# A change to a kernel

A Trainium2 kernel in raw Bass. Each change is traced through the code before it is run; then its result is given, and at the end why.

## The inputs

From the reference program:

~~~python
D_MODEL = 2048
BATCH = 1
SEQ = 256
DEPTH = 1
CHUNK = 64
D_MIX = D_MODEL
D_LRU = D_MIX // 2
N_LRU_HEADS = 8
LRU_HEAD_DIM = D_LRU // N_LRU_HEADS
D_SC = D_MIX - D_LRU
N_SC_GROUPS = 16
SC_GROUP_DIM = D_SC // N_SC_GROUPS
LRU_CONV_W = 4
SC_CONV_W = 3
RG_C = 8.0
D_FF = 5632
EPS = 1e-6
D_IN = 2 * D_LRU + 3 * D_SC
kernel_name = "hybrid_rglru_shortconv_macaron_block"
_drawn_inputs = setup_inputs
def setup_inputs(seed: int = 0) -> dict:
    key = jax.random.key(seed)
    ks = jax.random.split(key, 32)
    f32 = jnp.float32
    def nrm(k, shape, fan_in):
        return jax.random.normal(k, shape, f32) * (fan_in ** -0.5)
    def gain(k, shape):
        return 1.0 + 0.05 * jax.random.normal(k, shape, f32)
    L = DEPTH
    u = jax.random.uniform(ks[20], (L, D_LRU), f32, 0.9, 0.999)
    a0 = u ** (1.0 / RG_C)
    lam = jnp.log(a0) - jnp.log1p(-a0)
    return {
        "x": jax.random.normal(ks[0], (BATCH, SEQ, D_MODEL), f32),
        "ffn1_pre_g": gain(ks[1], (L, D_MODEL)),
        "ffn1_w_gate": nrm(ks[2], (L, D_MODEL, D_FF), D_MODEL),
        "ffn1_w_up": nrm(ks[3], (L, D_MODEL, D_FF), D_MODEL),
        "ffn1_w_down": nrm(ks[4], (L, D_FF, D_MODEL), D_FF),
        "ffn1_post_g": gain(ks[5], (L, D_MODEL)),
        "mix_pre_g": gain(ks[6], (L, D_MODEL)),
        "w_in": nrm(ks[7], (L, D_MODEL, D_IN), D_MODEL),
        "lru_conv_w": nrm(ks[8], (L, LRU_CONV_W, D_LRU), LRU_CONV_W),
        "lru_conv_b": 0.01 * jax.random.normal(ks[9], (L, D_LRU), f32),
        "lru_w_r": nrm(ks[10], (L, N_LRU_HEADS, LRU_HEAD_DIM, LRU_HEAD_DIM), LRU_HEAD_DIM),
        "lru_b_r": 0.01 * jax.random.normal(ks[11], (L, N_LRU_HEADS, LRU_HEAD_DIM), f32),
        "lru_w_i": nrm(ks[12], (L, N_LRU_HEADS, LRU_HEAD_DIM, LRU_HEAD_DIM), LRU_HEAD_DIM),
        "lru_b_i": 0.01 * jax.random.normal(ks[13], (L, N_LRU_HEADS, LRU_HEAD_DIM), f32),
        "lru_lambda": lam,
        "sc_conv_w": nrm(ks[14], (L, SC_CONV_W, D_SC), SC_CONV_W),
        "w_out": nrm(ks[15], (L, D_MIX, D_MODEL), D_MIX),
        "mix_post_g": gain(ks[16], (L, D_MODEL)),
        "ffn2_pre_g": gain(ks[17], (L, D_MODEL)),
        "ffn2_w_gate": nrm(ks[18], (L, D_MODEL, D_FF), D_MODEL),
        "ffn2_w_up": nrm(ks[19], (L, D_MODEL, D_FF), D_MODEL),
        "ffn2_w_down": nrm(ks[21], (L, D_FF, D_MODEL), D_FF),
        "ffn2_post_g": gain(ks[22], (L, D_MODEL)),
    }
def setup_inputs(seed=0):
    import zlib
    import numpy as np
    out = dict(_drawn_inputs(seed))
    spreads = {}
    factors = {'lru_conv_b': 3.309, 'lru_b_r': 64.0, 'lru_b_i': 52.549, 'ffn2_post_g': 3.577}
    for name, (base, spread) in spreads.items():
        noise = np.random.default_rng([zlib.crc32(name.encode()), seed]).standard_normal(out[name].shape)
        drawn = base * np.exp(spread * noise) if base else spread * noise
        out[name] = __import__('jax').numpy.asarray(drawn.astype(out[name].dtype))
    for name, factor in factors.items():
        out[name] = (out[name] * factor).astype(out[name].dtype)
    return out
~~~

## The kernel

This version passes the check below. Parts that the changes do not touch are left out, as marked.

~~~python
import concourse.bass as bass
from concourse import mybir
from contextlib import ExitStack
P = 128
TOK = 2
W = 512
GK = 2
SLOTS = 4
EPS = 1e-6
def hybrid_block_kernel(nc, x, f1_pre, f1_wg, f1_wu, f1_wd, f1_post, mix_pre, w_in, conv_w, conv_b,
                        w_r, b_r, w_i, b_i, lam, sc_w, w_out, mix_post, f2_pre, f2_wg, f2_wu, f2_wd,
                        f2_post, out):
# ... lines 13 to 22 left out
    MC = W // P
# ... lines 24 to 26 left out
    GP, GF = KD // GK, KF // GK
# ... lines 28 to 36 left out
    before, uses, last_use, count = [], [], [None] * SLOTS, [0] * SLOTS
# ... lines 38 to 107 left out
    with ctx:
# ... lines 109 to 164 left out
        t_hi = [over("t_hi0", [P, 3, W], f32r, resid_at + 4 * TOK * D),
                over("t_hi1", [P, 3, W], f32r, region_at + 4 * KF * T + 4 * (KF - 2 * MC) * T)]
# ... lines 167 to 199 left out
        xc, o = at("xc", [P, MC, T], o)
        rr, o = at("rr", [P, MC, T], o)
        ii, o = at("ii", [P, MC, T], o)
        gl0, o = at("gl0", [P, MC, T], o)
        gl1, o = at("gl1", [P, MC, T], o)
        xpad, o = at("xpad", [P, MC, pad + T], o)
        assert o <= 4 * KF * T
        o = 4 * KF * T + 4 * KD * T
        aa, o = at("aa", [P, MC, T], o)
        bb, o = at("bb", [P, MC, T], o)
        cc, o = at("cc", [P, MC, T], o)
        yc, o = at("yc", [P, MC, T], o)
        yy, o = at("yy", [P, MC, T], o)
        w_ri, o = at("w_ri", [P, 2, HEADS, P], o)
        gl = (gl0, gl1)
        ps = ctx.enter_context(nc.psum_tensor("ps", [P, 8 * W], f32))
        XP, HD = 4, 6
        def bank(n, width=W, start=0):
# ... lines 218 to 243 left out
        blk_hi = sem("blk_hi")
# ... lines 245 to 300 left out
        def seven(q, p):
            return p in SEVEN[q[1]]
# ... lines 303 to 343 left out
        BLOCKS = [(0, 0), (0, 1), (1, 0), (1, 1), (0, 2), (0, 3), (1, 2), (1, 3)]
        NBLK = len(BLOCKS)
# ... lines 346 to 364 left out
        Z_TAKE = {(q + 2, 0): q for q in range(NZ - 1)}
        del Z_TAKE[8, 0]
        Z_TAKE[8, 3] = 6
        Z_TAKE[NZ, 5] = NZ - 1
        Y_PART = {(6, 6): 0, (8, 0): 1, (8, 5): 2, (NZ, 5): 3}
        block = ctx.enter_context(nc.Block())
        @block.sync
        def _(sync):
            def load(pl, j, src):
                s = pl.slot(j)
                if not pl.first(j):
                    sync.wait_ge(lo_ready, pl.freed(j))
                sync.dma_start(raw[:, s], src).then_inc(raw_full[s], 16)
            def load_gain(g, first=0, end=D):
                sync.dma_start(gpost[:, first:end], g[:, first:end].broadcast_to([P, end - first])).then_inc(gpost_in, 16)
            def load_small_b():
                row = 0
                for a, n in ((mix_pre[0].rearrange("(k p) -> k p", p=P), KD), (f2_pre[0].rearrange("(k p) -> k p", p=P), KD)):
                    sync.dma_start(small_b[row:row + n, :], a).then_inc(small_b_in, 16)
                    row += n
                for a, n in ((conv_w[0].rearrange("t (k p) -> (t k) p", p=P), TAPS_A),
                             (conv_b[0].rearrange("(k p) -> k p", p=P), 1), (b_r[0], 1), (b_i[0], 1),
                             (lam[0].rearrange("(k p) -> k p", p=P), 1),
                             (sc_w[0].rearrange("t (k p) -> (t k) p", p=P), TAPS_B)):
                    sync.dma_start(small_b[row:row + n * HEADS, :], a).then_inc(small_b_in, 16)
                    row += n * HEADS
            def load_chunk(pl, w, c, js):
                for j in js:
                    load(pl, j, w[:, GK * j:GK * j + GK, columns(c)])
            def ffn(f):
                up, down = starts[f"up{f + 1}"], starts[f"down{f + 1}"]
                w_gate, w_up, w_down = ffn_w[f]
                for j in range(GP):
                    load_chunk(Place(up), w_gate, 0, [j])
                    for k in (X_LOADS[j] if f == 0 else ()):
                        t, c = BLOCKS[k]
                        sync.dma_start(resid[:, t, columns(c)], x_v[:, t, columns(c)]).then_inc(x_in[k], 16)
                if f == 0:
                    load_small_b()
                for j in range(GP):
                    load_chunk(Place(up + GP), w_up, 0, [j])
                    if f == 1 and j == 3:
                        sync.wait_ge(resid_new, 2 * NBLK)
                        sync.dma_start(keep, resid[:]).then_inc(resid_kept, 16)
                load_half(f, w_gate, (0, 0))
                with sync.Fori(0, (HALVES - 2) // TURN) as it:
                    for c in range(1, 1 + TURN):
                        load_half(f, (w_gate, w_up)[c % 2], (it, c))
                load_half(f, w_up, (0, HALVES - 1))
                for g in range(NU):
                    if g < 4:
                        sync.wait_ge(unit_used, unit_count(f, (0, HALVES - 1), 4 + g))
                    else:
                        sync.wait_ge(d_used, d_count(f, g - 4))
                    if g == DS[ND - NF_D - 1] + 4:
                        load_gain((f1_post, f2_post)[f], 0, 2 * W)
                    first = 2 * W * (g // GF)
                    k, b = GK * KK[g], d_raw[d_place(g)]
                    if g in DS:
                        sync.dma_start(b[:, B12], w_down[:, k + 1, first + W:first + 2 * W]
                                       ).then_inc(d_b12[pair_sem(f, g)], 16)
                        sync.dma_start(b[:, B21:B22 + 1].rearrange("p n c -> p (n c)"),
                                       w_down[:, k, first:first + 2 * W]).then_inc(d_full[g % 4], 16)
                        sync.dma_start(b[:, B11], w_down[:, k + 1, first:first + W]).then_inc(d_full[g % 4], 16)
                    else:
                        sync.dma_start(b.rearrange("p (k n) c -> p k (n c)", k=GK),
                                       w_down[:, k:k + GK, first:first + 2 * W]).then_inc(d_full[g % 4], 16)
                pl = Place(down)
                for j in range(2 * SLOTS):
                    if j < SLOTS:
                        if j % 2 == 0:
                            sync.wait_ge(d_used, d_count(f, NU - 4 + j // 2))
                        sync.dma_start(raw[:, pl.slot(j)], w_down[:, GK * j:GK * j + GK, columns(2)]
                                       ).then_inc(raw_full[pl.slot(j)], 16)
                    else:
                        load(pl, j, w_down[:, GK * (j - SLOTS):GK * (j - SLOTS) + GK, columns(3)])
                    if j == SLOTS - 1:
                        for t in range(TOK):
                            sync.dma_start(resid[:, t], keep[:, t] if f else x_v[:, t]).then_inc(resid_back, 16)
                        sync.wait_ge(d_used, d_count(f, DS[-1]))
                        load_gain((f1_post, f2_post)[f], 2 * W)
            def load_half(f, w, q):
                it, c = q
                for p in ((2, 0, 1, 3, 4, 5, 6, 7) if c == 0 else range(GP)):
                    if c == 0 and p < 4:
                        old = Place(starts[f"up{f + 1}"])
                        if p < 2:
                            sync.wait_ge(lo_ready, old.count(2 * GP - 3 + 2 * p))
                        elif p == 2:
                            sync.wait_ge(blk_sq, NBLK * (2 * f + 1))
                            if f:
                                sync.wait_ge(resid_kept, 16)
                    first = W + 2 * W * (c // 2)
                    def cols(b, n):
                        return (slice(first + b * W, first + b * W + n * W) if isinstance(it, int)
                                else ds(it * (TURN * W) + (first + b * W), n * W))
                    raw_u = unit(u_raw, p)
                    if seven(q, p):
                        old, r = ((it, c), p - 4) if p >= 4 else ((it, c - 1), p + 4)
                        if old[1] >= 0 and seven(old, r):
                            sync.wait_ge(pair_used, seven_count(f, old, r))
                        elif old[1] >= 0:
                            sync.wait_ge(unit_used, unit_count(f, old, r))
                        sync.dma_start(raw_u[:, B12], w[:, GK * p + 1, cols(1, 1)]).then_inc(pair_raw[p], 16)
                    if q[1] or p >= 4:
                        sync.wait_ge(unit_used, unit_count(f, q, p - 4))
                    if seven(q, p):
                        sync.dma_start(raw_u[:, B21:B22 + 1].rearrange("p n c -> p (n c)"),
                                       w[:, GK * p, cols(0, 2)]).then_inc(unit_raw[p % 4], 16)
                        sync.dma_start(raw_u[:, B11], w[:, GK * p + 1, cols(0, 1)]).then_inc(unit_raw[p % 4], 16)
                    else:
                        sync.dma_start(raw_u.rearrange("p (k n) c -> p k (n c)", k=GK),
                                       w[:, GK * p:GK * p + GK, cols(0, 2)]).then_inc(unit_raw[p % 4], 16)
            HEADS_LOAD = {(1, 4): (0, w_r), (2, 2): (1, w_i)}
            X_LOADS = ((0, 1), (2,), (3,), (4, 5, 6, 7), (), (), (), ())
            ffn(0)
            for q, (kind, jc) in enumerate(Z):
                for j in range(GP):
                    if (q, j) in HEADS_LOAD:
                        m, w = HEADS_LOAD[q, j]
                        sync.wait_ge(w_used, starts["in"])
                        sync.dma_start(w_ri[:, m], w[0].rearrange("h d e -> d h e")).then_inc(heads_in, 16)
                    elif (q, j) == (3, 0):
                        sync.wait_ge(fg_done, TOK * NC)
                        load_gain(mix_post)
                    load_chunk(Place(starts["in"] + GP * q), w_in_v, Z_COL[kind] // W + jc, [j])
            load_chunk(Place(starts["out"]), w_out_v, 0, range(GP))
            with sync.Fori(0, NC - 1) as it:
                load_chunk(Place(starts["out"] + GP, it, GP), w_out_v, it + 1, range(GP))
            ffn(1)
            for n in range(TOK * NC):
                t, c = n // NC, n % NC
                sync.wait_ge(resid_new, 2 * NBLK + n + 1)
                sync.dma_start(out_v[:, t, columns(c)], resid[:, t, columns(c)]).then_inc(stored, 16)
            sync.wait_ge(stored, 16 * TOK * NC)
        @block.gpsimd
        def _(pool):
            pool.memset(power[:], -0.5).then_inc(pool_set, 1)
            pool.memset(ident[:], 0.0).then_inc(pool_set, 1)
            pool.wait_ge(pool_set, 2)
            pool.affine_select(out=ident[:], in_=ident[:], compare_op=ALU.not_equal, fill=1.0, base=0,
                               pattern=[[-1, P]], channel_multiplier=1).then_inc(pool_set, 1)
            def post(d):
                for t in range(TOK):
                    pool.wait_ge(mean_post, TOK * d + t + 1)
                    pool.tensor_tensor(rstd[:, 0, t:t + 1], mean[:, 0, t:t + 1], power[:, 0:1],
                                       ALU.pow).then_inc(rstd_post, 1)
            def splits(r):
                pl = Place(starts[PHASE[r]])
                for j in POOL_SPLITS[r]:
                    pool.wait_ge(hi_ready, pl.count(j))
                    pool.wait_ge(lo_ready, pl.count(j - 1))
                    s = pl.slot(j)
                    pool.tensor_tensor(w_lo[:, s], raw[:, s], w_hi[:, s].bitcast(f32), ALU.subtract
                                       ).then_inc(lo_ready, 1)
            def pre(r):
                pool.wait_ge(mean_pre, r + 1)
                pool.tensor_tensor(rstd[:, 1, :], mean[:, 1, :], power[:], ALU.pow).then_inc(rstd_pre, 1)
            def forms(f):
                for k, (t, c) in enumerate(BLOCKS):
                    pool.wait_ge(blk_lo, NBLK * 2 * f + k + 1)
                    tiles = slice(MC * c, MC * c + MC)
                    pool.tensor_tensor(x32[:, tiles, part(t)], xT_hi[:, tiles, part(t)].bitcast(f32),
                                       xT_lo[:, tiles, part(t)].bitcast(f32), ALU.add).then_inc(x32_done, 1)
                pool.wait_ge(x32_done, NBLK * (f + 1))
                def form(name, p):
                    return xf32[:, FORM[p, name]:FORM_END:6, 1]
                def tile(p, k, t):
                    return x32[:, 2 * p + k:KD:4, part(t)]
                base = NF * f
                pool.tensor_tensor(form("D1", 0), tile(0, 1, 0), tile(0, 1, 1), ALU.subtract).then_inc(form_sum, 1)
                pool.tensor_tensor(xf32[:, FORM[0, "D2"], 1], x32[:, 0, part(0)], x32[:, 0, part(1)], ALU.subtract
                                   ).then_inc(form_sum, 1)
                pool.tensor_tensor(form("D1", 1), tile(1, 1, 0), tile(1, 1, 1), ALU.subtract).then_inc(form_sum, 1)
                pool.tensor_tensor(form("D2", 1), tile(1, 0, 0), tile(1, 0, 1), ALU.subtract).then_inc(form_sum, 1)
                pool.tensor_tensor(form("S1", 0), tile(0, 1, 1), tile(0, 0, 1), ALU.add).then_inc(form_sum, 1)
                pool.wait_ge(form_sum, base + 5)
                pool.tensor_tensor(form("S2", 0), form("S1", 0), tile(0, 1, 0), ALU.subtract).then_inc(form_sum, 1)
                pool.wait_ge(form_sum, base + 6)
                pool.tensor_tensor(form("S4", 0), tile(0, 0, 0), form("S2", 0), ALU.subtract).then_inc(form_sum, 1)
                def one(name):
                    return xf32[:, FORM[3, name], 1]
                pool.tensor_tensor(one("S1"), x32[:, 7, part(1)], x32[:, 6, part(1)], ALU.add).then_inc(form_sum, 1)
                pool.wait_ge(form_sum, base + 8)
                pool.tensor_tensor(one("S2"), one("S1"), x32[:, 7, part(0)], ALU.subtract).then_inc(form_sum, 1)
                pool.wait_ge(form_sum, base + 9)
                pool.tensor_tensor(one("S4"), x32[:, 6, part(0)], one("S2"), ALU.subtract).then_inc(form_sum, 1)
            def pair_sums(f):
                for q in range(HALVES):
                    for p in SEVEN[q]:
                        first = W + 2 * W * (q // 2)
                        pool.wait_ge(pair_raw[p], pair_count(f, (0, q), p))
                        pool.dma_start(unit(u_raw, p)[:, B12], ffn_w[f][q % 2][:, GK * p + 1, first:first + W],
                                       accum_op=ALU.add).then_inc(pair_sum[p], 16)
            def down_pairs(f):
                for g in DS:
                    if u1_by_dve(f, g):
                        continue
                    n, first = pair_sem(f, g), 2 * W * (g // GF)
                    pool.wait_ge(d_b12[n], d_pairs(f, g))
                    pool.dma_start(d_raw[d_place(g)][:, B12], ffn_w[f][2][:, GK * KK[g] + 1, first:first + W],
                                   accum_op=ALU.add).then_inc(d_pair[n], 16)
            forms(0)
            pre(0)
            pair_sums(0)
            down_pairs(0)
            post(0)
            pool.wait_ge(w_used, starts["in"])
            pool.memset(xpad[:, :, 0:pad], 0.0).then_inc(pads_set, 1)
            splits(1)
            pre(1)
            post(1)
            splits(2)
            forms(1)
            pre(2)
            pair_sums(1)
            down_pairs(1)
            post(2)
        @block.scalar
        def _(act):
            sc = nc.scalar
            act.dma_start(small_a[:], f1_pre[0].rearrange("(k p) -> k p", p=P)).then_inc(small_a_in, 16)
            act.wait_ge(pool_set, 1)
            sc.activation(act_g[:, 0, 0:1], power[:, 0:1], ACT.Copy).then_inc(table_in, 1)
            act.wait_ge(table_in, 1)
            def split(pl, j):
                s = pl.slot(j)
                act.wait_ge(raw_full[s], pl.loaded(j))
                if not pl.first(j):
                    act.wait_ge(w_used, pl.freed(j))
                sc.copy(w_hi[:, s], raw[:, s]).then_inc(hi_ready, 1)
            def bank_square(n, t, out=act_g):
                sc.activation(out[:, t], bank(n * 2 + t), ACT.Square,
                              accum_out=sums[:, 0, t, (slice(n, n + 1) if isinstance(n, int) else ds(n, 1))]
                              ).then_inc(sq_done, 1)
            def last_square(d, t):
                if d != 1:
                    act.wait_ge(rest_added, TOK * NC * (d // 2) + 3 * TOK + t + 1)
                elif t == 0:
                    act.wait_ge(tok0_done, 1 + NC)
                else:
                    act.wait_ge(w_used, starts["up2"])
                bank_square(NC - 1, t)
            def block_hi(r, k):
                t, c = BLOCKS[k]
                act.wait_ge(blk_xp, NBLK * r + k + 1)
                for m in range(MC):
                    f = MC * c + m
                    ins = sc.activation(xT_hi[:, f, part(t)], bank(2 * c + t, P, m * P), ACT.Copy,
                                        scale=cst[:, r * KD + f:r * KD + f + 1])
                ins.then_inc(blk_hi, 1)
            def block_squares(r, j):
                for k in (2 * j, 2 * j + 1):
                    t, c = BLOCKS[k]
                    if r:
                        act.wait_ge(resid_new, NBLK * (r - 1) + k + 1)
                    if k or r:
                        act.wait_ge(blk_sq, NBLK * r + k)
                    sc.activation(act_g[:, t], resid[:, t, columns(c)], ACT.Square,
                                  accum_out=sums[:, 1, t, c:c + 1]).then_inc(blk_sq, 1)
            def hand_over(r):
                pl = Place(starts[PHASE[r]])
                act.wait_ge(cst_ready, min(r, 1) + 1)
                for what, n in order(HI_FIRST if r == 0 else HI):
                    if what == "split":
                        split(pl, n)
                    elif what == "hi":
                        block_hi(r, n)
                    else:
                        last_square(r - 1, n)
            def hidden_copy(f, r, src, first, t):
                act.wait_ge(hid_xp, r)
                tiles = slice(first, first + MC) if isinstance(first, int) else ds(first, MC)
                sc.copy(hT32[:, tiles, part(t)], bank(src).rearrange("p (m q) -> p m q", q=P)).then_inc(hT_out, 1)
            def pair_copy(f, q, n, src=XB):
                t, k = n // 2, n % 2
                it, c = q
                i = c // 2 - 1
                r = ROUNDS * f + TOK + 2 * TOK * i + n + 1
                first = MC * (1 + 2 * i + k)
                if not isinstance(it, int):
                    r, first = it * (TURN * TOK) + r, it * (TURN * MC) + first
                hidden_copy(f, r, src, first, t)
            def form_hi_of(f, *ns):
                for n in ns:
                    act.wait_ge(form_sum, NF * f + n + 1)
                    sc.copy(xf[:, FORMS[n], 0], xf32[:, FORMS[n], 1]).then_inc(form_hi, 1)
            FORMS_AT = {GP + 5: (0, 1), GP + 6: (2,), GP + 7: (3,)}
            def first_chunks(f):
                pl = Place(starts[f"up{f + 1}"])
                for j in range(GP, 2 * GP):
                    if j < GP + 4:
                        block_squares(2 * f, j - GP)
                    if f == 0 and j == GP + 6:
                        act.wait_ge(lam_neg, 1)
                        sc.activation(soft[:, 1], soft[:, 0], ACT.Sigmoid).then_inc(lam_sig, 1)
                    split(pl, j)
                    form_hi_of(f, *FORMS_AT.get(j, ()))
                half_hi(f, (0, 0), 0)
                form_hi_of(f, 4, 5, 6)
                act.wait_ge(w_used, pl.count(GP - 1))
                act.wait_ge(rstd_pre, 1 + 2 * f)
                for t in range(TOK):
                    sc.activation(act_g[:, t], bank(t), ACT.Silu, scale=rstd[:, 1, t:t + 1]).then_inc(silu_done, 1)
                half_hi(f, (0, 0), 1)
            def half_hi(f, q, p):
                act.wait_ge(unit_raw[p % 4], raw_count(f, q, p))
                if q[1] == 0 and p < 2:
                    act.wait_ge(w_used, Place(starts[f"up{f + 1}"]).count(2 * GP - 3 + 2 * p))
                if seven(q, p):
                    act.wait_ge(pair_sum[p], pair_count(f, q, p))
                sc.copy(unit(u_hi, p), unit(u_raw, p)).then_inc(unit_hi, 1)
            def sums_hi(f, q, p):
                u = seven_sem(q, p)
                if seven_place(q, p) > 1:
                    act.wait_ge(unit_used, two_back(f, q, p))
                act.wait_ge(sums_done, sums_count(f, q, p))
                sc.copy(t_hi[u][:], tsum[:, u]).then_inc(t_hi_done, 1)
            def m1_copy(f, q):
                it, c = q
                act.wait_ge(bank_done, lin(q, 5, 5 * HALVES * f + 1))
                if c == 0:
                    act.wait_ge(hid_done, TOK * (f + 1))
                elif c % 2 == 0:
                    act.wait_ge(pair_hid, lin(q, 1, TOK * PAIRS * f))
                else:
                    act.wait_ge(hid_xp, lin(q, TOK, ROUNDS * f))
                sc.copy(product(q, 0), bank(M1)).then_inc(m1_out, 1)
            def half_copy(f, q, n):
                if q[1] == 0 and n < TOK:
                    hidden_copy(f, ROUNDS * f + n + 1, XB, 0, n)
                elif q[1] and q[1] % 2 == 0:
                    pair_copy(f, q, n)
            def gate_silu(f, q):
# ... lines 699 to 703 left out
            def half_steps(f, q, last=False):
# ... lines 705 to 708 left out
                if seven(q, 3):
# ... lines 710 to 733 left out
            def hidden_hi(f, b):
                r = ROUNDS * f + (TOK if b == 0 else TOK + 2 * TOK * ((b + 1) // 2))
                act.wait_ge(hT_out, r)
                tiles = slice(MC * b, MC * b + MC)
# ... lines 738 to 819 left out
            def down_hi(f, p):
# ... lines 821 to 824 left out
                elif p in DS:
# ... lines 826 to 841 left out
            def z_take(q):
# ... lines 843 to 846 left out
                for h in range(2):
# ... lines 848 to 851 left out
                    elif kind == "lru":
# ... lines 853 to 855 left out
            def gates(jc, what, ms):
                for m in ms:
                    hd = jc * MC + m
# ... lines 859 to 863 left out
                        sc.activation(ii[:, m], bank(HD + m % 2, T, T), ACT.Sigmoid,
                                      bias=cst[:, B_I + hd:B_I + hd + 1]).then_inc(head_sig, 1)
                    elif what == "exp":
                        act.wait_ge(head_sig, hd + 1)
                        sc.activation(aa[:, m], rr[:, m], ACT.Exp, scale=sp8n[:, hd:hd + 1]).then_inc(a_done, 1)
                    else:
                        act.wait_ge(a_done, hd + 1)
                        sc.activation(rr[:, m], rr[:, m], ACT.Tanh, scale=sp4[:, hd:hd + 1]).then_inc(tanh_done, 1)
                if what == "root":
                    act.wait_ge(tanh_done, MC * (jc + 1))
                    sc.activation(bb[:], rr[:], ACT.Sqrt).then_inc(sqrt_done, 1)
            GATES = {}
            for jc in range(JC):
                q = Z.index(("lru", jc)) + 3
                GATES[q, 2] = ((jc, "sigmoid", (0, 1)),)
                GATES[q, 5] = ((jc, "sigmoid", (2, 3)),)
                GATES[q, 6] = ((jc, "exp", (0, 1)),)
                GATES[q, 7] = ((jc, "exp", (2, 3)), (jc, "tanh", (0, 1)))
                GATES[q + 1, 1] = ((jc, "tanh", (2, 3)),)
                GATES[q + 1, 2 if jc else 5] = ((jc, "root", ()),)
            def mixer_steps(q, j):
                if q == 1 and j < 4:
                    block_squares(1, j)
                if (q, j) in Z_TAKE:
                    z_take(Z_TAKE[q, j])
                if (q, j) in Z_SCALE:
                    z_scale(Z_SCALE[q, j])
                for jc, what, ms in GATES.get((q, j), ()):
                    gates(jc, what, ms)
                if (q, j) in Y_PART:
                    n = Y_PART[q, j]
                    act.wait_ge(y_ready, n + 1)
                    sc.copy(hT_hi[:, MC * n:MC * n + MC, :], yy[:]).then_inc(y_hi, 1)
            ffn(0)
            hand_over(1)
            for q in range(1, NZ):
                for j in range(GP):
                    mixer_steps(q, j)
                    split(Place(starts["in"] + GP * q), j)
            for j in range(GP):
                mixer_steps(NZ, j)
                split(Place(starts["out"]), j)
            summed_chunks(starts["out"], GP, 3)
            ffn(1)
            last_square(2, 0)
            last_square(2, 1)
        @block.vector
        def _(dve):
            ve = nc.vector
            steps = [0]
            def chain(ins):
                steps[0] += 1
                ins.then_inc(step, 1)
                dve.wait_ge(step, steps[0])
            def split(pl, j):
                s = pl.slot(j)
                dve.wait_ge(hi_ready, pl.count(j))
                ve.tensor_tensor(w_lo[:, s], raw[:, s], w_hi[:, s].bitcast(f32), ALU.subtract
                                 ).then_inc(lo_ready, 1)
            def gain_bank(d, n, t):
                dve.wait_ge(sq_done, n * TOK + (TOK * NC * d + t + 1))
                dve.wait_ge(gpost_in, 16 * ((1, 3, 4)[d] + (d != 1 and n >= 2)))
                out = kept(n)[:, t] if d != 1 and n < 2 else bank(n * 2 + t)
                ve.tensor_tensor(out, bank(n * 2 + t), gpost[:, columns(n)], ALU.mult).then_inc(fg_done, 1)
            def post_norm(d, t):
                k = 1 if d == 1 else 4
                dve.wait_ge(sq_done, TOK * NC * d + TOK * (NC - 1) + t + 1)
                ve.reduce_sum(tot[:, 0, t:t + 1], sums[:, 0, t], axis=AX.X).then_inc(tot_post, 1)
                dve.wait_ge(tot_post, TOK * d + t + 1)
                ve.tensor_scalar(mean[:, 0, t:t + 1], tot[:, 0, t:t + 1], k / D, k * EPS, ALU.mult, ALU.add
                                 ).then_inc(mean_post, 1)
            def update(d, n, t, c):
                dve.wait_ge(rstd_post, TOK * d + t + 1)
                if d != 1:
                    dve.wait_ge(resid_back, 32 * (d // 2 + 1))
                    if c < 2:
                        dve.wait_ge(kept_out, 2 * TOK * (d // 2) + TOK * c + t + 1)
                dve.wait_ge(fg_done, TOK * NC * d + TOK * c + t + 1)
                ve.scalar_tensor_tensor(out=resid[:, t, columns(c)], in0=bank(2 * c + t),
                                        scalar=rstd[:, 0, t:t + 1], in1=resid[:, t, columns(c)],
                                        op0=ALU.mult, op1=ALU.add).then_inc(resid_new, 1)
            def block_lo(r, k):
                t, c = BLOCKS[k]
                dve.wait_ge(blk_hi, NBLK * r + k + 1)
                for m in range(MC):
                    f = MC * c + m
                    ins = ve.scalar_tensor_tensor(out=xT_lo[:, f, part(t)], in0=bank(2 * c + t, P, m * P),
                                                  scalar=cst[:, r * KD + f:r * KD + f + 1],
                                                  in1=xT_hi[:, f, part(t)].bitcast(f32),
                                                  op0=ALU.mult, op1=ALU.subtract)
                ins.then_inc(blk_lo, 1)
            def hand_over(r):
                pl = Place(starts[PHASE[r]])
                for what, n in order((LO_FIRST, LO_REST, LO)[r]):
                    if what == "split":
                        if n - 1 in POOL_SPLITS[r]:
                            dve.wait_ge(lo_ready, pl.count(n - 1))
                        split(pl, n)
                    elif what == "lo":
                        block_lo(r, n)
                    elif what == "post":
                        post_norm(r - 1, n)
                    elif what == "rest":
                        add_rest(0, n, NC - 1)
                    elif what == "bank":
                        gain_bank(r - 1, NC - 1, n)
                    else:
                        update(r - 1, n, *BLOCKS[n])
            def pre_norm(r):
                dve.wait_ge(blk_sq, NBLK * (r + 1))
                ve.reduce_sum(tot[:, 1, :], sums[:, 1], axis=AX.X).then_inc(tot_pre, 1)
                dve.wait_ge(tot_pre, r + 1)
                ve.tensor_scalar(mean[:, 1, :], tot[:, 1, :], 1 / D, EPS, ALU.mult, ALU.add).then_inc(mean_pre, 1)
            def hidden(f):
                dve.wait_ge(w_used, starts[f"up{f + 1}"] + 2 * GP)
                dve.wait_ge(silu_done, TOK * (f + 1))
                for t in range(TOK):
                    ve.scalar_tensor_tensor(out=hid[:, t], in0=bank(2 + t), scalar=rstd[:, 1, t:t + 1],
                                            in1=act_g[:, t], op0=ALU.mult, op1=ALU.mult).then_inc(hid_done, 1)
            def pair_hidden(f, q, t):
                dve.wait_ge(act_ready, lin(q, 1, TOK * PAIRS * f + t))
                dve.wait_ge(evac, lin(q, EVAC, EVAC * (HALVES * f + 1)))
                ve.scalar_tensor_tensor(out=half(q)[t][:], in0=half(q)[t][:], scalar=rstd[:, 1, t:t + 1],
                                        in1=half((0, 0))[t][:], op0=ALU.mult, op1=ALU.mult).then_inc(pair_hid, 1)
            def hidden_lo(f, b):
                dve.wait_ge(hT_hi_done, FC * f + b + 1)
                if b >= 2:
                    dve.wait_ge(d_form, 8 * f + (8 if b >= FC - 2 else 4))
                tiles = slice(MC * b, MC * b + MC)
                ve.tensor_tensor(hT_lo[:, tiles], hT32[:, tiles], hT_hi[:, tiles].bitcast(f32), ALU.subtract
                                 ).then_inc(hT_lo_done, 1)
            def form_lo_of(f, *ns):
                for n in ns:
                    dve.wait_ge(form_hi, NF * f + n + 1)
                    if n in (4, 5, 7, 8):
                        dve.wait_ge(form_sum, NF * f + n + 2)
                    ve.tensor_tensor(xf[:, FORMS[n], 1], xf32[:, FORMS[n], 1], xf[:, FORMS[n], 0].bitcast(f32),
                                     ALU.subtract).then_inc(form_lo, 1)
            FORMS_AT = {GP + 5: (0, 1), GP + 6: (2,), GP + 7: (3,)}
            def first_chunks(f):
                pl = Place(starts[f"up{f + 1}"])
                for j in range(GP, 2 * GP):
                    if j == GP + 4:
                        pre_norm(2 * f)
                    if f == 0 and j in (GP + 5, GP + 7):
                        softplus(("lambda", "series")[j == GP + 7])
                    split(pl, j)
                    form_lo_of(f, *FORMS_AT.get(j, ()))
            def half_lo(f, q, p):
                dve.wait_ge(unit_hi, unit_count(f, q, p))
                if seven(q, p):
                    dve.wait_ge(sums_done, sums_count(f, q, p))
                ve.tensor_tensor(unit(u_lo, p), unit(u_raw, p), unit(u_hi, p).bitcast(f32), ALU.subtract
                                 ).then_inc(unit_lo, 1)
            def half_sums(f, q, p):
                n = seven_sem(q, p)
                dve.wait_ge(unit_raw[p % 4], raw_count(f, q, p))
                dve.wait_ge(pair_sum[p], pair_count(f, q, p))
                if seven_place(q, p) > 1:
                    dve.wait_ge(unit_used, two_back(f, q, p))
                elif seven_place(q, p) == 1:
                    dve.wait_ge(form_sum, NF * (f + 1))
                b, u = unit(u_raw, p), tsum[:, n]
                ve.tensor_tensor(u[:, U2], b[:, B12], b[:, B22], ALU.subtract).then_inc(sums_done, 1)
                dve.wait_ge(sums_done, sums_count(f, q, p, 1))
                ve.tensor_tensor(u[:, V4:V3 + 1], b[:, B21:B11 + 1:2], u[:, U2:U2 + 1].broadcast_to([P, 2, W]),
                                 ALU.subtract).then_inc(sums_done, 1)
            def sums_lo(f, q, p):
# ... lines 1032 to 1034 left out
            def bank_sums(f, q, js):
                e = [product(q, b) for b in range(4)]
                base, banks = EVAC * HALVES * f, 5 * HALVES * f
                for j in js:
                    if j == 0:
                        dve.wait_ge(m1_out, lin(q, 1, HALVES * f + 1))
                        dve.wait_ge(bank_done, lin(q, 5, banks + 2))
                        ins = ve.tensor_tensor(e[1], bank(M6), e[0], ALU.add)
                    elif j == 1:
                        dve.wait_ge(evac, lin(q, EVAC, base + 1))
                        dve.wait_ge(unit_used, unit_count(f, q, LAST_SEVEN))
                        ins = ve.tensor_tensor(e[2], e[1], bank(M7), ALU.subtract)
                    elif j == 2:
                        dve.wait_ge(bank_done, lin(q, 5, banks + 4))
                        ins = ve.tensor_tensor(e[0], bank(M2), e[0], ALU.add)
                    elif j == 3:
                        dve.wait_ge(evac, lin(q, EVAC, base + 2))
                        ins = ve.tensor_tensor(e[1], bank(M3), e[1], ALU.subtract)
                    elif j == 4:
                        dve.wait_ge(bank_done, lin(q, 5, banks + 5))
                        ins = ve.tensor_tensor(e[3], bank(M5), e[2], ALU.subtract)
                    elif j == 5:
                        dve.wait_ge(evac, lin(q, EVAC, base + 4))
                        ins = ve.tensor_tensor(e[1], bank(M5), e[1], ALU.add)
                    else:
                        dve.wait_ge(evac, lin(q, EVAC, base + 5))
                        dve.wait_ge(unit_used, unit_count(f, q, GP - 1))
                        ins = ve.tensor_tensor(e[2], bank(M4), e[2], ALU.add)
                    ins.then_inc(evac, 1)
            def half_steps(f, q):
# ... lines 1065 to 1076 left out
                if seven(q, 3):
                    half_sums(f, q, 3)
                half_lo(f, q, 3)
                if seven(q, 3):
# ... lines 1081 to 1106 left out
            def ffn(f):
# ... lines 1108 to 1138 left out
                for g in DS[:ND - NF_D]:
# ... lines 1140 to 1144 left out
                    for n in range(4):
                        if g == DS[1]:
                            down_form(f, n, True)
                        elif g == DS[3]:
# ... lines 1149 to 1177 left out
            def down_form(f, n, late=False):
# ... lines 1179 to 1189 left out
                elif n != D1:
                    dve.wait_ge(d_form, 8 * f + 4 * late + n)
                if n == S1:
                    ins = ve.tensor_tensor(form(S1), tile(1, 1), tile(0, 1), ALU.add)
                elif n == S2:
                    ins = ve.tensor_tensor(form(S2), form(S1), tile(1, 0), ALU.subtract)
                elif n == S4:
                    ins = ve.tensor_tensor(form(S4), tile(0, 0), form(S2), ALU.subtract)
                else:
                    ins = ve.tensor_tensor(form(D1), tile(1, 0), tile(1, 1), ALU.subtract)
                ins.then_inc(d_form, 1)
# ... lines 1201 to 1211 left out
            def down_sums(f, p):
# ... lines 1213 to 1222 left out
                elif p > DS[0]:
# ... lines 1224 to 1245 left out
            def add_rest(f, t, c):
# ... lines 1247 to 1253 left out
                elif c == 2:
                    dve.wait_ge(w_used, pl.count(SLOTS - 1))
                elif t == 0:
# ... lines 1257 to 1261 left out
            def softplus(what):
# ... lines 1263 to 1270 left out
                elif what == "series":
# ... lines 1272 to 1286 left out
            def conv(dst, m, first_col, taps, weights, bias, done=None):
                for k in range(taps):
                    src = xpad[:, m, first_col + k:first_col + k + T]
                    wk = cst[:, weights + HEADS * k:weights + HEADS * k + 1]
                    if k == 0 and bias is not None:
                        ins = ve.tensor_scalar(dst[:, m], src, wk, bias, ALU.mult, ALU.add)
                    elif k == 0:
                        ins = ve.tensor_scalar(dst[:, m], src, wk, None, ALU.mult)
                    else:
                        ins = ve.scalar_tensor_tensor(out=dst[:, m], in0=src, scalar=wk, in1=dst[:, m],
                                                      op0=ALU.mult, op1=ALU.add)
                    if k == taps - 1 and done is not None:
                        ins.then_inc(done, 1)
                    else:
                        chain(ins)
            def lru_conv(jc, m):
                hd = jc * MC + m
                dve.wait_ge(z_taken, 2 * Z.index(("lru", jc)) + 2)
                if jc:
                    dve.wait_ge(head_mm, MC * jc)
                conv(xc, m, 0, TAPS_A, CONV_W + hd, cst[:, CONV_B + hd:CONV_B + hd + 1], xc_ready)
            def lru(jc, what):
                if what == "ix":
                    dve.wait_ge(head_sig, jc * MC + MC)
                    chain(ve.tensor_tensor(ii[:], ii[:], xc[:], ALU.mult))
                elif what == "b":
# ... lines 1313 to 1316 left out
                elif what[0] == "s":
# ... lines 1318 to 1324 left out
            def z_take(q):
# ... lines 1326 to 1331 left out
                elif kind == "b":
# ... lines 1333 to 1343 left out
            def short_conv(jc, m):
                ft = jc * MC + m
# ... lines 1346 to 1348 left out
            LRU_CONV = {(Z.index(("lru", jc)) + 2, 1 + m): (jc, m) for jc in range(JC) for m in range(MC)}
# ... lines 1350 to 1355 left out
            def mixer_steps(q, j):
# ... lines 1357 to 1366 left out
                if (q, j) in Y_PART:
                    n = Y_PART[q, j]
                    dve.wait_ge(y_hi, n + 1)
                    ve.tensor_tensor(hT_lo[:, MC * n:MC * n + MC, :], yy[:],
                                     hT_hi[:, MC * n:MC * n + MC, :].bitcast(f32), ALU.subtract).then_inc(y_lo, 1)
# ... lines 1372 to 1392 left out
        def _(pe):
# ... lines 1394 to 1421 left out
            def block_transpose(r, k):
                t, c = BLOCKS[k]
                if r:
                    pe.wait_ge(resid_new, NBLK * (r - 1) + k + 1)
                else:
                    pe.wait_ge(x_in[k], 16)
                for m in range(MC):
# ... lines 1429 to 1431 left out
            def first_chunk(r):
                pl = Place(starts[PHASE[r]])
                def mm(k, h):
# ... lines 1435 to 1437 left out
                    pe.wait_ge(blk_lo, NBLK * r + k + 1)
# ... lines 1439 to 1450 left out
                for k in range(2, NBLK):
                    mm(k, 0)
                    if k + 2 < NBLK:
# ... lines 1454 to 1464 left out
            def hidden_transpose(f, t):
# ... lines 1466 to 1468 left out
                for m in range(MC):
                    last = te.transpose(bank(XB, P, m * P), hid[:, t, m * P:m * P + P], ident[:])
                last.then_inc(hid_xp, 1)
            def pair_transpose(f, q, n, dst):
# ... lines 1473 to 1476 left out
                for m in range(MC):
# ... lines 1478 to 1483 left out
            def half_unit(f, q, p):
# ... lines 1485 to 1498 left out
                elif c == 1 and p == 3:
                    pe.wait_ge(form_lo, NF * (f + 1))
                if not seven(q, p):
# ... lines 1502 to 1594 left out
            def down_unit(f, g):
# ... lines 1596 to 1623 left out
                elif g == DS[ND - NF_D - 1]:
                    pe.wait_ge(d_form_lo, 8 * f + 8)
                elif first:
# ... lines 1627 to 1659 left out
            def z_transpose(q):
# ... lines 1661 to 1663 left out
                for t in range(TOK):
                    for m in range(MC):
# ... lines 1666 to 1668 left out
            def head_products(jc, ms):
                for m in ms:
                    hd = jc * MC + m
# ... lines 1672 to 1731 left out
~~~

## The check

Each version is built for the chip and then run in the instruction-level simulator with its race detector on. The run must end, and the outputs must be finite and agree with the reference within bounds. A version can fail by a data race, a semaphore race, a deadlock, NaN or inf, wrong values, a read of memory that it has not written, or a refusal by the build. The simulator fills memory that was never written with NaN and refuses most reads of bytes that still belong to an earlier tile.

## Change 1, to the kernel above

~~~diff
--- before.py
+++ after.py
@@ -612,7 +612,8 @@
                     f = MC * c + m
                     ins = sc.activation(xT_hi[:, f, part(t)], bank(2 * c + t, P, m * P), ACT.Copy,
                                         scale=cst[:, r * KD + f:r * KD + f + 1])
-                ins.then_inc(blk_hi, 1)
+                    if m % 2:
+                        ins.then_inc(blk_hi, 1)
             def block_squares(r, j):
                 for k in (2 * j, 2 * j + 1):
                     t, c = BLOCKS[k]
@@ -944,8 +945,9 @@
                                         op0=ALU.mult, op1=ALU.add).then_inc(resid_new, 1)
             def block_lo(r, k):
                 t, c = BLOCKS[k]
-                dve.wait_ge(blk_hi, NBLK * r + k + 1)
                 for m in range(MC):
+                    if m % 2 == 0:
+                        dve.wait_ge(blk_hi, MC // 2 * (NBLK * r + k) + m // 2 + 1)
                     f = MC * c + m
                     ins = ve.scalar_tensor_tensor(out=xT_lo[:, f, part(t)], in0=bank(2 * c + t, P, m * P),
                                                   scalar=cst[:, r * KD + f:r * KD + f + 1],
~~~

### Trace

1. The hunks in order.
 - Hunk 1, `block_hi` (ScalarE): `ins.then_inc(blk_hi, 1)` moves into the `m` loop under `if m % 2:`. It touches `blk_hi`, writes of `xT_hi`, and reads of PSUM `bank(2 * c + t, P, m * P)`.
 - Hunk 2, `block_lo` (VectorE): one wait per block becomes two, at m=0 and m=2, with a new formula. It touches `blk_hi`, the same PSUM bank, `xT_hi` and `xT_lo`.
 - Shapes, operands, dtypes and allocations stay the same.

2. Producer count. `MC = W // P` is 512/128 = 4, so m runs 0..3 and the increments sit on m=1 and m=3, two per block. `BLOCKS` has eight entries, so `NBLK` = 8. With b = NBLK*r + k, `blk_hi` is 2b before block b, 2b+1 after m=1 and 2b+2 after m=3. For b=0 the values are 1 and 2; for b=11 (r=1, k=3), 23 and 24; for b=23 (r=2, k=7), 47 and 48.

3. Consumer count. The wait is `MC // 2 * (NBLK * r + k) + m // 2 + 1`. At m=0 it is 2b+1, at m=2 it is 2b+2. For b=0 that is 1 and 2; for b=11, 23 and 24; for b=23, 47 and 48. Every value is reached by exactly the increment that finishes the wanted pair. Could a later block's increment satisfy it early? All printed increments come from the one ScalarE queue, which the Trainium skill's TensorE page calls strict FIFO, and the count is cumulative. The formula closes. Whether omitted lines wait on `blk_hi` cannot be read; the printed `first_chunk` of PE waits on `blk_lo`, still one per block.

4. SBUF data. Does VectorE read an `xT_hi` tile before it is written? At wait 2b+1, tiles m=0 and m=1 of the block are covered; at 2b+2, m=2 and m=3. The two `scalar_tensor_tensor` instructions after each wait read only `xT_hi[:, f, part(t)]` with f = MC*c+m in that pair. ScalarE meanwhile writes tiles f with m=2,3, which are disjoint. `blk_lo` still rides on the last m after both waits. No SBUF overlap follows.

5. Deadlock. Does the early wake create a cycle? ScalarE's `block_hi` waits only on `act.wait_ge(blk_xp, NBLK * r + k + 1)` and on `cst_ready` in `hand_over`; neither waits on the first half of `block_lo`. The last wait needs no more than the old one did. No new cycle appears.

6. PSUM. Which banks do the two engines read during a block? `ps` is `[P, 8 * W]` float32; W=512 floats is 2 KiB, one bank. `bank(2 * c + t, P, m * P)` names a width of 128 at start 0, 128, 256 or 384, so by its arguments the four tiles are the four 512-byte quarters of one 2 KiB bank, over all 128 partitions. For k=0, (t,c) = (0,0) gives bank 0; for k=3, (1,1) gives bank 3; for k=7, (1,3) gives bank 7. The body of `bank` is left out, but its use `bank(n * 2 + t)` for a whole 512-column chunk agrees.

7. What keeps ScalarE's m=2 and m=3 reads apart from VectorE's m=0 and m=1 reads? Before the change, VectorE waited for the single increment on m=3, so every ScalarE read of that bank had finished. Now `blk_hi` = 2b+1 arrives when m=1 completes. ScalarE goes on to the m=2 `sc.activation` with no wait, while VectorE is released into `in0=bank(2 * c + t, P, 0)`. For k=0, ScalarE reads columns 256..511 of bank 0 while VectorE reads columns 0..255 of bank 0. No semaphore orders them in either direction; `blk_lo` is raised later and `block_hi` does not wait on it.

8. Are two reads of disjoint columns harmless? The Trainium skill's PSUM page says the opposite: ScalarE and VectorE on one bank and 32-partition quadrant at once raise `PSUM_COLLISION`, reads against reads included and disjoint columns included, with wrong data for the readers. Both cover all four quadrants. The suspicion stands: an unordered pair on one bank, repeated for all blocks of all three hand-overs.

9. Weighing. The counts, SBUF tiles and waits close. The fault left is the same-bank access of two engines, which nothing orders on any schedule; actual overlap depends on VectorE arriving promptly. No wrong count or unwritten read competes with it. The remaining doubt is whether the detector reports two reads as a conflict. The forecast is a PSUM bank conflict, first met at an early `block_hi`/`block_lo` pair of the first hand-over.

Verdict before the run: it fails with a data race (chance of passing: 27 in 100).

### Result

The version failed with a data race.

~~~text
PsumBankConflict: PSUM bank conflict (core 0): DVE READ(ps) and the earlier Activation READ(ps) both use PSUM bank 0, partitions 0-31, and nothing orders them: the earlier instruction is Activation instruction #7 and engine DVE is only synchronized with Activation instructions through #5.
Prior Instruction I-2035 : ACT Activation out=[dt.float32r@xT_hi_set+768:[[4096, 128], [1, 128]]] in=[dt.float32@ps_set+384:[[4096, 128], [1, 128]], 0, dt.float32@cst_set+3:[[136, 128], [1, 1]], 0] func=ActivationFunctionType.Copy  update:S[blk_hi]++1
Current Instruction I-4338 : DVE TensorScalarPtr wait:S[blk_hi]>=1 out=[dt.float32r@xT_lo_set:[[4096, 128], [1, 128]]] in=[dt.float32@ps_set:[[4096, 128], [1, 128]], dt.float32@cst_set:[[136, 128], [1, 1]], dt.float32@xT_hi_set:[[4096, 128], [1, 128]]] op0=AluOpType.mult reverse0=False op1=AluOpType.subtract reverse1=False apply_transpose=False is_tensor_scalar_addr=False is_scalar_tensor_tensor=True is_tensor_tensor_scan=False negate_second_output=False 
  Fil
~~~

## Trying a fix

Step 7 found it: `I-4338`, released at `blk_hi` 1 by #5, reads bank 0 unordered with `I-2035`, #7, the m=3 read. A repair must keep concurrent halves in different quadrants; splitting partitions, not `m`, retains the early start and adds no wait on ScalarE.

~~~diff
--- before.py
+++ after.py
@@ -609,10 +609,11 @@
                 t, c = BLOCKS[k]
                 act.wait_ge(blk_xp, NBLK * r + k + 1)
-                for m in range(MC):
-                    f = MC * c + m
-                    ins = sc.activation(xT_hi[:, f, part(t)], bank(2 * c + t, P, m * P), ACT.Copy,
-                                        scale=cst[:, r * KD + f:r * KD + f + 1])
-                    if m % 2:
-                        ins.then_inc(blk_hi, 1)
+                for h in range(2):
+                    rows = slice(h * P // 2, (h + 1) * P // 2)
+                    for m in range(MC):
+                        f = MC * c + m
+                        ins = sc.activation(xT_hi[rows, f, part(t)], bank(2 * c + t, P, m * P)[rows, :], ACT.Copy,
+                                            scale=cst[rows, r * KD + f:r * KD + f + 1])
+                    ins.then_inc(blk_hi, 1)
             def block_squares(r, j):
                 for k in (2 * j, 2 * j + 1):
@@ -946,12 +947,13 @@
             def block_lo(r, k):
                 t, c = BLOCKS[k]
-                for m in range(MC):
-                    if m % 2 == 0:
-                        dve.wait_ge(blk_hi, MC // 2 * (NBLK * r + k) + m // 2 + 1)
-                    f = MC * c + m
-                    ins = ve.scalar_tensor_tensor(out=xT_lo[:, f, part(t)], in0=bank(2 * c + t, P, m * P),
-                                                  scalar=cst[:, r * KD + f:r * KD + f + 1],
-                                                  in1=xT_hi[:, f, part(t)].bitcast(f32),
-                                                  op0=ALU.mult, op1=ALU.subtract)
+                for h in range(2):
+                    dve.wait_ge(blk_hi, 2 * (NBLK * r + k) + h + 1)
+                    rows = slice(h * P // 2, (h + 1) * P // 2)
+                    for m in range(MC):
+                        f = MC * c + m
+                        ins = ve.scalar_tensor_tensor(out=xT_lo[rows, f, part(t)], in0=bank(2 * c + t, P, m * P)[rows, :],
+                                                      scalar=cst[rows, r * KD + f:r * KD + f + 1],
+                                                      in1=xT_hi[rows, f, part(t)].bitcast(f32),
+                                                      op0=ALU.mult, op1=ALU.subtract)
                 ins.then_inc(blk_lo, 1)
             def hand_over(r):
~~~

VectorE now reads partitions 0 to 63 while ScalarE may still read 64 to 127: different quadrants, which the message's own naming of partitions 0-31 suggests the detector separates. Counts stay 2b+1 and 2b+2, and `blk_lo` still follows both halves. The new risks are slicing the result of the left-out `bank`, and a left-out wait on `blk_hi` that still counts one increment per block. Both look unlikely; no new wait can deadlock. Chance of passing: 86 in 100.

The patched version passed the check.

The run confirms the patch on the simulator; the patched version was not run on a chip. The patch cures the fault: the halves that may overlap lie in different quadrants. VectorE is still released before ScalarE has finished the block, but the hand-over by pairs of `m` goes, and each block takes eight instructions per engine instead of four. The first increment now follows four activations of 128 columns each, as many as the whole block took before change 1, so "retains the early start" holds only against the end of the block's activations, not against the kernel before the change. "must keep concurrent halves in different quadrants" is too strong: the message says "nothing orders them", so ordering them would also do. The forecast's "Both look unlikely" guessed at left-out lines.

## Why change 1 failed

The rule, in the message and on the Trainium skill's PSUM page: two engines on one bank and 32-partition quadrant must be ordered, reads against reads and disjoint columns included. Before the change, the one increment on the block's last activation ordered them.

A chip could give wrong results: the page reports status 1004 when such reads overlap, and that colliding readers mostly get wrong data. Whether these two would overlap in time was not tested.

The trace in hindsight. The forecast was right. Step 7 decided it, with step 8's rule. Step 5 is false in "waits only on": `hand_over` also interleaves `split`, which waits on `raw_full` and `w_used`, and `last_square`, with its own waits; the new counts still add no wait beyond the old one. Step 4's "read only" is false too: the `scalar_tensor_tensor` also reads `cst` and the PSUM bank, and step 6 takes up the bank. The recounted values of steps 2 and 3 hold, and the patched version keeps them, with the two increments now by halves of the partitions. Step 6 rests on the left-out body of `bank`; the message's offsets in bank 0 bear it out. Step 8's "all blocks of all three hand-overs" rests partly on the left-out `order` lists; only the first pair is shown by the run. The doubt whether the detector reports two reads is settled: it does.

To carry over. When a semaphore between two of TensorE, ScalarE and VectorE is raised earlier so that the waiting engine starts earlier, check whether the signalling engine still accesses the same PSUM bank and quadrant after the early increment, even at other columns.
